# A change to a kernel

A Trainium2 kernel in raw Bass. Each change is traced through the code before it is run; then its result is given, and at the end why.

## The inputs

From the reference program:

~~~python
D_MODEL = 1024
BATCH = 1
SEQ = 256
DEPTH = 2
CHUNK = 64
N_MIXERS = 2
N_SSM_LAYERS = (DEPTH + N_MIXERS - 1) // N_MIXERS
N_ATTN_LAYERS = DEPTH // N_MIXERS
SSM_GROUP = 16
SSM_GROUPS = D_MODEL // SSM_GROUP
SSM_STATE = 64
DT_MIN = 1e-3
DT_MAX = 1e-1
DIFF_HEAD_DIM = 64
DIFF_HEADS = D_MODEL // (2 * DIFF_HEAD_DIM)
V_HEAD_DIM = 2 * DIFF_HEAD_DIM
ROPE_THETA = 10000.0
Q_BLOCK = 128
N_EXPERT_GROUPS = 4
EXPERTS_PER_GROUP = 8
TOP_K = 2
D_EXPERT = D_MODEL // 4
EPS = 1e-6
kernel_name = "hybrid_s5_diffattn_hiermoe_stream"
_drawn_inputs = setup_inputs
def setup_inputs(seed: int = 0) -> dict:
    key = jax.random.key(seed)
    ks = jax.random.split(key, 32)
    f32 = jnp.float32
    def nrm(k, shape, scale):
        return jax.random.normal(k, shape, f32) * scale
    NA, NB, L = N_SSM_LAYERS, N_ATTN_LAYERS, DEPTH
    G, P, HG = SSM_GROUPS, SSM_STATE, SSM_GROUP
    NG, NE, F = N_EXPERT_GROUPS, EXPERTS_PER_GROUP, D_EXPERT
    D = D_MODEL
    n_idx = jnp.arange(P, dtype=f32)
    return {
        'x': nrm(ks[0], (BATCH, SEQ, D), 1.0),
        'norm_mix_g': 1.0 + nrm(ks[1], (L, D), 0.02),
        'norm_ffn_g': 1.0 + nrm(ks[2], (L, D), 0.02),
        'final_norm_g': 1.0 + nrm(ks[3], (D,), 0.02),
        'ssm_w_in': nrm(ks[4], (NA, D, D), D ** -0.5),
        'ssm_lam_re': -0.5 + nrm(ks[5], (NA, G, P), 0.01),
        'ssm_lam_im': math.pi * n_idx + nrm(ks[6], (NA, G, P), 0.01),
        'ssm_log_dt': jax.random.uniform(ks[7], (NA, G), f32, math.log(DT_MIN), math.log(DT_MAX)),
        'ssm_b_re': nrm(ks[8], (NA, G, P, HG), (0.5 / HG) ** 0.5),
        'ssm_b_im': nrm(ks[9], (NA, G, P, HG), (0.5 / HG) ** 0.5),
        'ssm_c_re': nrm(ks[10], (NA, G, HG, P), (0.5 / P) ** 0.5),
        'ssm_c_im': nrm(ks[11], (NA, G, HG, P), (0.5 / P) ** 0.5),
        'ssm_d': nrm(ks[12], (NA, D), 1.0),
        'ssm_w_glu': nrm(ks[13], (NA, D, 2 * D), D ** -0.5),
        'attn_w_qkv': nrm(ks[14], (NB, D, 3 * D), D ** -0.5),
        'attn_lambda_q1': nrm(ks[15], (NB, DIFF_HEAD_DIM), 0.1),
        'attn_lambda_k1': nrm(ks[16], (NB, DIFF_HEAD_DIM), 0.1),
        'attn_lambda_q2': nrm(ks[17], (NB, DIFF_HEAD_DIM), 0.1),
        'attn_lambda_k2': nrm(ks[18], (NB, DIFF_HEAD_DIM), 0.1),
        'attn_subln_g': 1.0 + nrm(ks[19], (NB, V_HEAD_DIM), 0.02),
        'attn_w_o': nrm(ks[20], (NB, D, D), D ** -0.5),
        'moe_w_router_group': nrm(ks[21], (L, D, NG), D ** -0.5),
        'moe_b_router_group': nrm(ks[22], (L, NG), 0.01),
        'moe_w_router_expert': nrm(ks[23], (L, D, NG, NE), D ** -0.5),
        'moe_b_router_expert': nrm(ks[24], (L, NG, NE), 0.01),
        'moe_w_gate': nrm(ks[25], (L, NG, NE, D, F), D ** -0.5),
        'moe_w_up': nrm(ks[26], (L, NG, NE, D, F), D ** -0.5),
        'moe_w_down': nrm(ks[27], (L, NG, NE, F, D), F ** -0.5),
    }
def setup_inputs(seed=0):
    import zlib
    import numpy as np
    out = dict(_drawn_inputs(seed))
    spreads = {}
    factors = {'final_norm_g': 3.013, 'ssm_lam_re': 8.0, 'attn_subln_g': 3.108}
    for name, (base, spread) in spreads.items():
        noise = np.random.default_rng([zlib.crc32(name.encode()), seed]).standard_normal(out[name].shape)
        drawn = base * np.exp(spread * noise) if base else spread * noise
        out[name] = __import__('jax').numpy.asarray(drawn.astype(out[name].dtype))
    for name, factor in factors.items():
        out[name] = (out[name] * factor).astype(out[name].dtype)
    return out
~~~

## The kernel

This version passes the check below. Parts that the changes do not touch are left out, as marked.

~~~python
import math
from contextlib import ExitStack
import numpy as np
import concourse.bass as bass
from concourse import mybir
F32 = mybir.dt.float32
I32 = mybir.dt.int32
BF16 = mybir.dt.bfloat16
ALU = mybir.AluOpType
ACT = mybir.ActivationFunctionType
AX = mybir.AxisListType
P = 128
D = 1024
T = 256
TT = T // P
# ... lines 16 to 18 left out
M = T // SB
PAIRS = 32
PC = 32
OCT = 8
SEG = 8
# ... lines 24 to 27 left out
E = NG * NE
QE = 4
NQ = E // QE
SLOTS = 32
MAXPASS = T // SLOTS
# ... lines 33 to 49 left out
C_STEP = C_ROPE + TT * 4 * 32
C_UPTO = C_STEP + NQ * 7
C_TURN = C_UPTO + 9 * 8
C_N = C_TURN + 1
def slot_plan():
    dense = range(6 * NQ, 6 * NQ + 16)
    order, used, plan = [(s, None) for s in TURNS] + [(SPLIT, None), (SPLIT1, None)], list(DENSE), []
    for i in range(2 * 6 * NQ + 8):
        at = next(n for n, (s, _) in enumerate(order) if not (s == LATE and i in dense) and not (s == SPLIT and i >= 6 * NQ) and not (s == SPLIT1 and i <= 6 * NQ + 16))
        if i == 6 * NQ + 16:
            at = next(n for n, (s, _) in enumerate(order) if s == LATE)
        if i == 6 * NQ + 17:
            at = next(n for n, (s, _) in enumerate(order) if s == SPLIT1)
# ... lines 63 to 67 left out
def constants():
# ... lines 69 to 81 left out
    for tt in range(TT):
        c[:, C_ROPE + 128 * tt:C_ROPE + 128 * (tt + 1)] = rope[tt]
    c[:, C_STEP:C_STEP + NQ * 7] = np.tile(SLOTS * np.arange(1, 8), NQ)
# ... lines 85 to 92 left out
def build(nc, a, out):
    with ExitStack() as ctx:
        ctx.enter_context(nc.allow_non_contiguous_dma(reason="short runs of the small parameters"))
        def sb(name, shape, dt=F32):
            return ctx.enter_context(nc.sbuf_tensor(name, shape, dt))
        def sem(name):
            return ctx.enter_context(nc.semaphore(name))
        ring = sb("ring", [P, UNITS, UNIT])
        x = sb("x", [P, TT, D])
        xr = sb("xr", [P, TT, KD, P])
        hT = sb("hT", [P, KD, T])
        gains = sb("gains", [P, 2, D])
        con = sb("con", [P, C_N])
# ... lines 106 to 112 stand in the diff
        before = con[:, C_BEFORE:C_ONES].bitcast(BF16)
        ones = con[:, C_ONES:C_MINUS].bitcast(BF16)
        minus = con[:, C_MINUS:C_SLOT].bitcast(BF16)
        def part(off, n):
            return work[:, off:off + n]
        Fw = part(0, 4096).rearrange("p (r c) -> p r c", r=PAIRS)
        W2 = part(4096, 8192).rearrange("p (i r c) -> p i r c", i=2, r=PAIRS)
        X = part(12288, 64 * M).rearrange("p (i l r h) -> p i l r h", i=2, l=SEG, r=PAIRS)
# ... lines 121 to 134 left out
        assert o <= 18400
# ... lines 136 to 168 left out
        o += 1024
        sel = part(o, 128).bitcast(BF16).rearrange("p (a s) -> p a s", a=TT)
        o += 128
        scw = part(o, 256).rearrange("p (a s) -> p a s", a=TT)
# ... lines 173 to 180 stand in the diff
        lowest = part(o, 1024)
        o += 1024
        parts = [v.bitcast(BF16).rearrange("p (a k q) -> p a k q", a=TT, k=KD)
                 for v in (xr[:, 0, :, :].rearrange("p k q -> p (k q)"), xr[:, 1, :, :].rearrange("p k q -> p (k q)"), lowest)]
        scales = part(3072, 2 * P).rearrange("p (a n) -> p a n", a=TT)
        grow = part(18432, P)
        gq = part(18400, 4 * KD).rearrange("p (i k) -> p i k", i=4)
        BACK = ((4, 3), (6, 7))
        yy = part(o, 1024)
        o += 1024
        lg = part(o, 72).rearrange("p (a n) -> p a n", a=TT)
        o += 72
# ... lines 193 to 195 left out
        o += 72
        msk = part(o, 32).bitcast(BF16).rearrange("p (a e) -> p a e", a=TT)
        o += 64
        rt = part(o, 512)
# ... lines 200 to 206 stand in the diff
        osb = [part(7168, 1024), part(6144, 1024)]
        oT = part(0, 2048).rearrange("p (k t) -> p k t", k=KD)
        rope1 = part(8192, 512)
        rope2 = part(8704, 512)
# ... lines 211 to 223 left out
        s_d = sem("d_in")
        s_con, s_x, s_lam, s_bc, s_router, s_gain0, s_gains, s_gain, s_att = (
            sem(n) for n in ("con_in", "x_in", "lam_in", "bc_in", "router_in", "gain0_in", "gains_in", "gain_in", "att_in"))
        landed = [sem(f"landed{u}") for u in range(SLOTN)]
        out_done = sem("out_done")
        dstep, pstep = sem("dve_steps"), sem("pool_steps")
        squares, var_ready, root_ready, normed = (sem(n) for n in ("squares", "var_ready", "root_ready", "normed"))
        hT_psum, hT_ready, hT_late = sem("hT_psum"), sem("hT_ready"), sem("hT_late")
        g_psum, g_kept = sem("g_psum"), sem("g_kept")
        h_back, p0_ready, p1_ready, r1_done, r2_done = (sem(n) for n in ("h_back", "p0_ready", "p1_ready", "r1_done", "r2_done"))
        mixed = sem("mixed")
        dt_ready, er_ready, arg_ready, sin_ready = (sem(n) for n in ("dt_ready", "er_ready", "arg_ready", "sin_ready"))
        lam_ready, lam_psum, c_psum, c_ready = (sem(n) for n in ("lam_ready", "lam_psum", "c_psum", "c_ready"))
        cleared, half_clear, rest_clear, warm = sem("cleared"), sem("half_clear"), sem("rest_clear"), sem("warm")
        u_done, u4_ready, u4_late = sem("u_done"), sem("u4_ready"), sem("u4_late")
        w1_ready, w1_first, w2_ready, w1_turned, w1T_ready = (
            sem(n) for n in ("w1_ready", "w1_first", "w2_ready", "w1_turned", "w1T_ready"))
        part_ready = sem("part_ready")
        k_done, k_ready, f_ready, v_done = (sem(n) for n in ("k_done", "k_ready", "f_ready", "v_done"))
        v_kept_x, v_kept_late = sem("v_kept_x"), sem("v_kept_late")
        bbar_ready, block_b, pow_ready = sem("bbar_ready"), sem("block_b"), sem("pow_ready")
        state = sem("state")
        y_done, gelu_ready, g_turned, g_ready = (sem(n) for n in ("y_done", "gelu_ready", "g_turned", "g_ready"))
        glu_done, sig_ready, glu_prod = sem("glu_done"), sem("sig_ready"), sem("glu_prod")
        logits_done, gate_sub, gate_exp, mask_ready, pos_done, cum_ready = (
            sem(n) for n in ("logits_done", "gate_sub", "gate_exp", "mask_ready", "pos_done", "cum_ready"))
        sel_ready, scw_ready, gathered, xg_ready = (sem(n) for n in ("sel_ready", "scw_ready", "gathered", "xg_ready"))
        gate_done, gu_done, sil_ready, hid_ready, turned = (
            sem(n) for n in ("gate_done", "gu_done", "sil_ready", "hid_ready", "turned"))
# ... lines 253 to 258 stand in the diff
        lam_sum, lam_exp = sem("lam_sum"), sem("lam_exp")
        scores_done, peak_ready, exp_ready, att_ready, att_turned, attT_ready, av_done = (
            sem(n) for n in ("scores_done", "peak_ready", "exp_ready", "att_ready", "att_turned", "attT_ready", "av_done"))
        osq, ovar, oroot, o_ready, o_turned, oT_ready, wo_done = (
            sem(n) for n in ("osq", "ovar", "oroot", "o_ready", "o_turned", "oT_ready", "wo_done"))
        final_ready = sem("final_ready")
# ... lines 265 to 280 left out
        MOST = 2 * MAXPASS * NQ
        def passes_of(eng, l, q):
            return (eng.value_load(cum[l][0:1, q + NQ:q + NQ + 1], min_val=0, max_val=MOST),
# ... lines 284 to 289 stand in the diff
            quad, j = n // 4, n % 4
            ups = ps[:, b, :].rearrange("p (c h l s) -> p c l h s", c=2, l=SEG, s=SB)
            dst = U4[32 * j:32 * j + 32, :, :].rearrange("p (c a) (l h) -> p c a l h", a=4, l=SEG)[:, 2 * b:2 * b + 2, quad, :, :]
            return copy(dst, ups[32 * quad:32 * quad + 32, :, :, :, SB - 1 - j])
        def inputs_kept(copy, o, b):
            src = ps[:, 2 * (o % 2) + b, :].rearrange("p (r i l h) -> p i l r h", r=4, i=2, l=SEG)
            pr = slice(OCT * o + 4 * b, OCT * o + 4 * b + 4)
            for i in range(2):
                copy(X[:, i, 0, pr, 1:SEG], src[:, i, SEG - 1, :, 0:SEG - 1])
                ins = copy(X[:, i, 1:SEG, pr, :], src[:, i, 0:SEG - 1, :, :])
# ... lines 300 to 302 left out
        def _(sp):
# ... lines 304 to 311 left out
            for i, n in enumerate(("re", "im")):
# ... lines 313 to 322 left out
            def whole(l, q, j):
                i = unit(l, q, j)
                here, _ = landing(i)
# ... lines 326 to 329 left out
                if slot_of(i) in (SPLIT, SPLIT1):
                    for e in range(2):
                        sp.dma_start(halves[slot_of(i)][e], src[:, e, :]).then_inc(here, 16)
                else:
                    sp.dma_start(places[slot_of(i)].rearrange("p (e n) -> p e n", e=2), src).then_inc(here, 16)
            def glu(half, c):
                u = GLU_AT[half][c]
                src = a["ssm_w_glu"][0].rearrange("(k p) n -> p k n", k=KD)
                c0 = 1024 * half + 512 * c
# ... lines 339 to 361 left out
            through = {}
            def freed(i):
# ... lines 364 to 382 left out
                if j < 2:
                    sp.wait_ge(gate_done, through[l, q])
                elif j < 4:
                    sp.wait_ge(gu_done, through[l, q])
                else:
                    sp.wait_ge(down_done, through[l, q] * 2 + 1)
# ... lines 389 to 450 left out
        def _(act):
# ... lines 452 to 458 left out
            def square(tt, src):
                act.activation(xr[:, tt, :, :].rearrange("p k q -> p (k q)"), src, ACT.Square,
                               accum_out=small[:, 8 + tt:9 + tt]).then_inc(squares, 1)
            def keep_turned(i, banks):
                for b in range(2):
                    if i == 0:
                        act.wait_ge(hT_psum, b + 1)
                    for k in (2 * b, 2 * b + 1):
                        ins = act.activation(hT[:, k, :], ps[:, banks + b, 256 * (k % 2):256 * (k % 2) + 256], ACT.Copy,
                                             scale=gq[:, i, k:k + 1])
                    ins.then_inc(hT_ready, 1)
            def norm(first):
                act.activation(small[:, 40:41], con[:, C_TURN:C_TURN + 1], ACT.Sqrt)
                act.wait_ge(scat1, first)
                for tt in range(TT):
                    square(tt, total_S[tt])
                act.wait_ge(var_ready, VARS[4])
                act.activation(small[:, 12:14], small[:, 10:12], ACT.Sqrt).then_inc(root_ready, 1)
            def norm_raw(first):
                act.wait_ge(scat1, first)
                for tt in range(TT):
                    act.copy(x[:, tt, 512:1024], ps[:, 2 * tt + 1, :]).then_inc(x_late, 1)
# ... lines 481 to 492 left out
            def root_tile(i, tt):
                act.wait_ge(var_ready, VARS[i] + tt)
                act.activation(small[:, 12 + tt:13 + tt], small[:, 10 + tt:11 + tt], ACT.Sqrt).then_inc(root_ready, 1)
            def keep_tile(i, tt):
                act.wait_ge(hT_psum, TURNED[i] + tt)
                for k in range(4):
                    ins = act.activation(hT[:, k, tt * P:(tt + 1) * P], ps[:, TURN_AT[i][tt], P * k:P * k + P], ACT.Copy,
                                         scale=gq[:, i, k:k + 1])
# ... lines 501 to 507 left out
            act.activation(small[:, 12:14], small[:, 10:12], ACT.Sqrt).then_inc(root_ready, 1)
            act.wait_ge(s_lam, 48)
            act.activation(small[0:32, 2:4], small[0:32, 0:2], ACT.Exp).then_inc(dt_ready, 1)
# ... lines 511 to 513 left out
            act.copy(gq[:, 0, :], ps[:, 7, 0:KD]).then_inc(g_kept, 1)
# ... lines 515 to 523 left out
            for i in range(2):
                act.copy(Cc[:, i, :, :].rearrange("p r c -> p (r c)"), ps[:, 4 + i, :]).then_inc(c_ready, 1)
            act.wait_ge(cleared, 2)
            for i in range(2):
                for g in range(2):
                    h = slice(64 * g, 64 * g + 64)
                    act.activation(Cb[h, i, :, 16 * g:16 * g + 16], ps[h, 4 + i, :].rearrange("p (r c) -> p r c", r=PAIRS),
                                   ACT.Copy, scale=(-1.0 if i else 1.0)).then_inc(c_ready, 1)
            def stack_by(b, ns):
                act.wait_ge(u_done, 2 * b + 2)
                for n in ns:
                    stack(act.copy, b, n).then_inc(u4_ready, 1)
# ... lines 536 to 539 left out
            for i in range(2):
                for g in range(2):
                    h = slice(64 * g, 64 * g + 64)
                    act.copy(BB[i][h, :, 16 * g:16 * g + 16], Bb[h, i, :, :]).then_inc(block_b, 1)
            def first(o):
# ... lines 545 to 548 left out
                for i in range(2):
                    act.copy(W1[o % 2][:, i, :, 0, :], BB[i][:, OCT * o:OCT * o + OCT, :]).then_inc(w1_first, 1)
# ... lines 551 to 557 left out
            def keep_x(o):
                for b in range(2):
                    act.wait_ge(v_done, 2 * o + b + 1)
                    inputs_kept(act.copy, o, b).then_inc(v_kept_late, 1)
            def own(half):
                act.wait_ge(k_ready, half + 1)
                if half == 0:
                    act.wait_ge(cleared, 6)
                for j in range(SB):
                    for r in range(4):
                        kps = ps[32 * r:32 * r + 32, 6 + half, :].rearrange("p (q n) -> p q n", q=KD // 2)
                        dst = Fw[32 * j:32 * j + 32, 16 * half:16 * half + 16, :].rearrange("p (q a) n -> p q a n", a=4)
                        act.copy(dst[:, :, r, 32 * (3 - j):P], kps[:, :, 0:32 * (j + 1)]).then_inc(f_ready, 1)
# ... lines 571 to 595 left out
            def keep_g(o):
                act.wait_ge(g_turned, o + 1)
                for c in range(2):
                    ins = act.copy(gT[:, 2 * o + c, :].rearrange("p (h l s) -> p s l h", h=SEG, s=SB),
# ... lines 600 to 623 left out
            act.activation(small[:, 40:41], con[:, C_TURN:C_TURN + 1], ACT.Sqrt)
# ... lines 625 to 627 left out
            def moe(l):
                act.activation(small[:, 40:41], small[:, 41:42], ACT.Exp)
                banks = [(tt, b) for tt in range(TT) for b in range(2)]
                def keep_part(i, done, counter, n):
                    tt, b = banks[n]
                    act.wait_ge(done, 4 * l + n + 1)
                    act.copy(parts[i][:, tt, :, 64 * b:64 * b + 64],
# ... lines 635 to 637 left out
                act.activation(rt[:, 8:16], rt[:, 8:16], ACT.Exp).then_inc(gate_exp, 1)
# ... lines 639 to 641 left out
                act.activation(rt[:, 128:144], rt[:, 128:144], ACT.Exp).then_inc(gate_exp, 1)
# ... lines 643 to 647 left out
                def keep_gathered():
                    for k in range(4, KD):
                        ins = act.activation(xg[:, k, :], ps[:, 5, P * (k - 4):P * (k - 4) + P], ACT.Copy,
                                             scale=gq[:, 2 * l + 1, k:k + 1])
                    ins.then_inc(xg_ready, 1)
                act.wait_ge(gathered, 2 * first_item(act, l) + 2)
                keep_gathered()
# ... lines 655 to 672 stand in the diff
                dma(lam4[:, n, :], a["attn_lambda_" + name][0].partition_broadcast(P), s_att)
            dma(subg, a["attn_subln_g"][0].partition_broadcast(P), s_att)
            norm_raw(total + 1)
            act.wait_ge(lam_sum, 1)
            act.activation(asm[:, 2:4], asm[:, 0:2], ACT.Exp).then_inc(lam_exp, 1)
            def keep_v(tt):
                act.wait_ge(rope_ready, tt + 1)
                for c in range(4, 6):
                    act.wait_ge(qkv_done, 6 * tt + c + 1)
                    act.activation(vv[:, tt, 512 * c - 2048:512 * c - 1536], ps[:, c if tt == 0 else c % 2, :], ACT.Copy,
                                   scale=small[:, 14 + tt:15 + tt]).then_inc(v_kept, 1)
            def keep_qk(tt, c):
                act.wait_ge(qk_turned, 4 * tt + c + 1)
                act.copy(qk[:, 4 * c:4 * c + 4, tt * P:(tt + 1) * P],
                         ps[:, (6 if tt == 0 else 2) + c % 2, :].rearrange("p (h t) -> p h t", h=4)).then_inc(qkT_ready, 1)
            def soft(g):
# ... lines 689 to 694 left out
                for j in range(2):
                    for h in range(heads):
                        n = heads * j + h
                        act.activation(Pb[:, g % 2, j, keys * h:keys * h + keys], ps[:, sbank + j, keys * h:keys * h + keys],
                                       ACT.Exp, bias=row[:, 8 + n:9 + n], scale=DH ** -0.5,
                                       accum_out=row[:, 16 + n:17 + n]).then_inc(exp_ready, 1)
            def keep_att(g):
# ... lines 702 to 704 left out
                act.copy(atT[:, g % 2, :], ps[:, groups[g][4], :]).then_inc(attT_ready, 1)
            def keep_o(g):
# ... lines 707 to 711 left out
                act.copy(dst, ps[:, groups[g][5], 0:512 if g < 2 else 256]).then_inc(osq, 1)
# ... lines 713 to 716 left out
            def keep_oT(n):
# ... lines 718 to 722 left out
                act.copy(dst, src.rearrange("p (h t) -> p h t", t=P)).then_inc(oT_ready, 1)
# ... lines 724 to 760 left out
            keep_oT(5)
            keep_tile(3, 0)
            square_tile(1, 8)
# ... lines 764 to 770 stand in the diff
            def link(ins):
                count[0] += 1
                ins.then_inc(dstep, 1)
                dve.wait_ge(dstep, count[0])
            TTo, TS, STT, RED = dve.tensor_tensor, dve.tensor_scalar, dve.scalar_tensor_tensor, dve.tensor_reduce
            def norm(i):
                dve.wait_ge(squares, 2 * i + 2)
                TS(small[:, 10:12], small[:, 8:10], 1.0 / D, EPS, ALU.mult, ALU.add).then_inc(var_ready, 1)
                dve.wait_ge(root_ready, VARS[i])
                link(dve.reciprocal(small[:, 14:16], small[:, 12:14]))
                dve.wait_ge(s_gain, 16)
                for tt in range(TT):
                    STT(xr[:, tt, :, :].rearrange("p k q -> p (k q)"), total_S[tt], small[:, 14 + tt:15 + tt],
                        gains[:, 1, :], ALU.mult, ALU.mult).then_inc(final_ready, 1)
            def scale_tile(tt):
                TS(scales[:, tt, :], ident, small[:, 14 + tt:15 + tt], None, ALU.mult).then_inc(normed, 1)
# ... lines 787 to 791 left out
            def var_tile(i, tt):
                dve.wait_ge(squares, 2 * i + 1 + tt)
                TS(small[:, 10 + tt:11 + tt], small[:, 8 + tt:9 + tt], 1.0 / D, EPS, ALU.mult, ALU.add).then_inc(var_ready, 1)
            def norm_tile(i, tt):
                dve.wait_ge(root_ready, VARS[i] + tt)
                link(dve.reciprocal(small[:, 14 + tt:15 + tt], small[:, 12 + tt:13 + tt]))
# ... lines 798 to 802 left out
            dve.memset(small[:, 41:42], 1.0).then_inc(warm, 1)
            dve.sem_inc(hid_ready, 1)
# ... lines 805 to 810 left out
            TS(small[:, 10:12], small[:, 8:10], 1.0 / D, EPS, ALU.mult, ALU.add).then_inc(var_ready, 1)
            dve.wait_ge(root_ready, 1)
            link(dve.reciprocal(small[:, 14:16], small[:, 12:14]))
# ... lines 814 to 817 left out
            dtb = spread(small[0:32, 2:4], 2, 64)
# ... lines 819 to 822 left out
            link(TS(V(0), L(3), 1.0 / (2 * math.pi), MAGIC, ALU.mult, ALU.add))
            link(TS(V(0), V(0), -MAGIC, None, ALU.add))
# ... lines 825 to 929 left out
            def skips(half):
                dve.wait_ge(k_done, 2 * half + 2)
                taps = ps[:, 6 + half, :].rearrange("p (q n) -> p q n", q=KD // 2)[:, :, 0:PC]
                TTo(taps, taps, skip[:, 4 * half:4 * half + 4, :], ALU.add).then_inc(k_ready, 1)
# ... lines 934 to 1000 left out
            def moe(l):
                r = lambda off, n: rt[:, off:off + TT * n].rearrange("p (a n) -> p a n", a=TT)
                c2 = lambda off: rt[:, off:off + TT]
                r48 = lambda off: rt[:, off:off + 64].rearrange("p (a g e) -> p a g e", a=TT, g=NG)
                base = 0 if l == 0 else dve.value_load(cum[0][0:1, 2 * NQ:2 * NQ + 1], min_val=1, max_val=MOST)
                dve.wait_ge(s_router, 128)
                dve.wait_ge(logits_done, l + 1)
                for tt in range(TT):
                    ins = TS(lg[:, tt, :], ps[:, 5, 36 * tt:36 * tt + 36], small[:, 14 + tt:15 + tt], None, ALU.mult)
                link(ins)
                gl, el = lg[:, :, 0:NG], lg[:, :, NG:].rearrange("p a (g e) -> p a g e", g=NG)
                link(RED(c2(0), gl, AX.X, ALU.max))
                TTo(r(8, 4), gl, spread(c2(0), 2, NG), ALU.subtract).then_inc(gate_sub, 1)
# ... lines 1014 to 1018 left out
                link(RED(r(64, 8), r48(192).rearrange("p a g e -> p a e g"), AX.X, ALU.add))
                link(RED(c2(0), r(64, 8), AX.X, ALU.max))
                TTo(r(128, 8), r(64, 8), spread(c2(0), 2, NE), ALU.subtract).then_inc(gate_sub, 1)
                b48 = rb[:, l, NG:].rearrange("p (g e) -> p g e", g=NG)
                link(TTo(r48(192), spread(b48, 1, TT), gb, ALU.mult))
                link(RED(r(80, 8), r48(192).rearrange("p a g e -> p a e g"), AX.X, ALU.add))
                dve.wait_ge(gate_exp, 2 * l + 2)
                link(RED(c2(2), r(128, 8), AX.X, ALU.add))
# ... lines 1027 to 1042 left out
                def weigh(strip, builds):
                    dve.wait_ge(sel_ready, 2 * builds + 2)
                    for tt in range(TT):
                        TTo(sel4(scw)[:, tt], sel4(sel)[:, tt],
                            spread(comb[:, tt, strip], 2, SLOTS), ALU.mult).then_inc(scw_ready, 1)
                def strip_of(i):
                    return bass.ds(dve.value_load(items[0:1, bass.ds(i, 1)], min_val=0, max_val=E - QE), QE)
                def slots_of(i):
                    return bass.ds(dve.value_load(items[0:1, bass.ds(i + ITEMS, 1)], min_val=0, max_val=T) + C_SLOT, SLOTS)
# ... lines 1052 to 1055 left out
                RED(rt[:, 0:8], ps[:, 5, 192:224].rearrange("p (q e) -> p q e", q=NQ), AX.X, ALU.max)
                link(STT(slot1[:, :, 0:E], ps[:, 5, 128:192].rearrange("p (a e) -> p a e", a=TT), 1.0, msk, ALU.add, ALU.mult))
                if l == 1:
                    dve.wait_ge(scw_ready, 2 * base + 2)
# ... lines 1060 to 1066 stand in the diff
                link(TS(counts, counts, 1.0, None, ALU.add))
                link(TTo(over.rearrange("p (q s) -> p q s", q=9), spread(counts, 1, 9),
                         con[:, C_UPTO:C_UPTO + 72].rearrange("p (q s) -> p q s", q=9), ALU.mult))
# ... lines 1070 to 1076 stand in the diff
                dve.wait_ge(gathered, 2 * (base + l) + 2)
                keep_gathered()
                dve.wait_ge(gate_exp, 2 * l + 1)
                RED(c2(40), r(8, 4), AX.X, ALU.add)
# ... lines 1081 to 1083 left out
                RED(c2(2), r(64, 8), AX.X, ALU.add)
                link(RED(c2(44), r(32, 4), AX.X, ALU.add))
# ... lines 1086 to 1090 left out
                weigh(slice(0, QE), base + 2 * l)
                IT = rt[:, 256:256 + ITEMS * 8].rearrange("p (i q) -> p i q", i=ITEMS)
                at_i = con[:, C_SLOT:C_SLOT + ITEMS]
                starts = local[:, 1:NQ]
                link(dve.tensor_copy(items[:, 2 * ITEMS:], local[:, 0:NQ]))
                link(TTo(IT[:, :, 0:7], spread(at_i, 2, 7), spread(starts, 1, ITEMS), ALU.is_gt))
                link(RED(rt[:, 64:96], IT[:, :, 0:7], AX.X, ALU.add))
                link(TTo(IT[:, :, 0:7], IT[:, :, 0:7], spread(rt[:, 192:199], 1, ITEMS), ALU.mult))
                link(RED(rt[:, 128:160], IT[:, :, 0:7], AX.X, ALU.add))
                link(STT(rt[:, 128:160], at_i, -1.0, rt[:, 128:160], ALU.add, ALU.subtract))
                link(TS(items[:, 0:ITEMS], rt[:, 64:96], float(QE), None, ALU.mult))
                link(TS(items[:, ITEMS:2 * ITEMS], rt[:, 128:160], float(SLOTS), float(T), ALU.mult, ALU.min))
                strip1, slots1 = strip_of(1), slots_of(1)
                dve.wait_ge(scw_ready, 2 * (base + l) + 2)
                select(strip1, slots1)
# ... lines 1106 to 1111 stand in the diff
                        dve.wait_ge(sil_ready, n + 1)
# ... lines 1113 to 1126 stand in the diff
                if l == 0:
                    total = passes_through(dve, 0)
                    dve.wait_ge(scat1, total + 1)
                    for tt in range(TT):
                        dve.tensor_copy(x[:, tt, 0:512], ps[:, 2 * tt, :]).then_inc(x_new, 1)
                    keep_tile(2, 0)
                    for tt in range(TT):
                        var_tile(2, tt)
                        dve.wait_ge(root_ready, VARS[2] + tt)
                        link(dve.reciprocal(small[:, 14 + tt:15 + tt], small[:, 12 + tt:13 + tt]))
                        rope = con[:, C_ROPE + 128 * tt:C_ROPE + 128 * tt + 128]
                        link(TS(rope, rope, small[:, 14 + tt:15 + tt], None, ALU.mult))
# ... lines 1139 to 1146 left out
            RED(asm[:, 0:2], rope1[:, 0:128].rearrange("p (n c) -> p n c", n=2), AX.X, ALU.add).then_inc(lam_sum, 1)
            dve.wait_ge(lam_exp, 1)
            link(TTo(asm[:, 4:5], asm[:, 3:4], asm[:, 2:3], ALU.subtract))
            link(TS(asm[:, 4:5], asm[:, 4:5], -lambda_init, None, ALU.add))
            link(TS(subg, subg, 1.0 - lambda_init, None, ALU.mult))
# ... lines 1152 to 1167 left out
            def peak(g):
# ... lines 1169 to 1176 left out
                link(RED(row[:, 0:2 * heads].rearrange("p (j h) -> p j h", j=2), sv, AX.X, ALU.max))
                TS(row[:, 8:8 + 2 * heads], row[:, 0:2 * heads], -(DH ** -0.5), None, ALU.mult).then_inc(peak_ready, 1)
# ... lines 1179 to 1199 left out
            def var_o(n):
# ... lines 1201 to 1206 left out
                link(RED(ovars[:, cols], sqv, AX.X, ALU.add))
                TS(ovars[:, cols], ovars[:, cols], 1.0 / P, EPS, ALU.mult, ALU.add).then_inc(ovar, 1)
# ... lines 1209 to 1250 left out
            norm_o(4)
            keep_tile(3, 0)
            add_mix(2, 2)
            add_mix(3, 3)
# ... lines 1255 to 1260 stand in the diff
        def _(pe):
            mm = pe.matmul
            def by_k(tt):
                return x[:, tt, :].rearrange("p (q k) -> p k q", k=KD)
            def turn():
                pe.wait_ge(normed, 2)
                for b in range(4):
                    for k in (2 * b, 2 * b + 1):
                        for tt in range(TT):
                            ins = mm(ps[:, b, 256 * (k % 2) + P * tt:256 * (k % 2) + P * tt + P], x[:, tt, P * k:P * k + P],
                                     scales[:, tt, :], start=True, stop=True)
                    ins.then_inc(hT_psum, 1)
            def turn_tile(i, tt):
                for k in range(KD):
                    if k % 4 == 0:
                        pe.wait_ge(x_late if k else x_new, tt + 1)
                    ins = mm(ps[:, TURN_AT[i][tt] + k // 4, P * (k % 4):P * (k % 4) + P], x[:, tt, P * k:P * k + P], ident,
                             start=True, stop=True)
                ins.then_inc(hT_psum, 1)
            def turn_raw(i, tt, g):
                pe.wait_ge(mixed, 4 * (i // 2) + 2 * tt + g + 1)
                rows = slice(64 * g, 64 * g + 64)
                for k in range(KD):
                    ins = mm(ps[rows, TURN_AT[i][tt] + k // 4, P * (k % 4):P * (k % 4) + P], by_k(tt)[:, k, rows], ident,
# ... lines 1285 to 1287 left out
            def normed_rows(l, tt, b):
                pe.wait_ge(normed, 2 * l + 3 + tt)
                mm(ps[:, BACK[tt][b], :].rearrange("p (k q) -> p q k", k=KD), scales[:, tt, :],
                   x[:, tt, 512 * b:512 * b + 512].rearrange("p (q k) -> p q k", k=KD),
                   start=True, stop=False, skip_group_check=True).then_inc(h_back, 1)
            def logits(l, tt):
# ... lines 1294 to 1297 left out
                for k in range(KD):
                    ins = mm(ps[:, 5, 36 * tt:36 * tt + 36], hT[:, k, tt * P:(tt + 1) * P], wr[:, l, k, :],
# ... lines 1300 to 1302 left out
            for first in (turned, down_done, scat0, scat1):
# ... lines 1304 to 1306 left out
            pe.transpose(ps[:, 7, 0:KD], grow[0:KD, :], ident[0:KD, 0:KD]).then_inc(g_psum, 1)
            turn()
            def inputs(c):
# ... lines 1310 to 1313 left out
                for k in range(KD):
                    if c == 0 and k % 2 == 0:
                        pe.wait_ge(hT_ready if k < 4 else hT_late, k // 2 % 2 + 1)
                    ins = mm(ps[:, c // 2, 256 * (c % 2):256 * (c % 2) + 256], win[c // 4][:, k, P * (c % 4):P * (c % 4) + P],
                             hT[:, k, :], start=(k == 0), stop=(k == KD - 1))
                ins.then_inc(u_done, 1)
            def turn_params():
                pe.wait_ge(lam_ready, 1)
                pe.wait_ge(s_d, 16)
                for n in range(4):
                    pe.transpose(lam_ps[:, n, :], lam2[:, n + 1, :], ident[0:32, 0:32]).then_inc(lam_psum, 1)
                pe.transpose(ps[:, 3, 192:200], drep[0:8, :], ident[0:8, 0:8]).then_inc(lam_psum, 1)
# ... lines 1326 to 1399 left out
            def y(o):
# ... lines 1401 to 1410 left out
                for i in range(2):
                    for r in across:
                        ins = mm(rows(r), Xs[o][:, i, r, :], W2[:, i, OCT * o + r, :], start=False, stop=(i == 1),
                                 skip_group_check=True)
# ... lines 1415 to 1448 left out
            def residual(l, tt, half):
                pe.wait_ge(mixed, 4 * l + 2 + 2 * tt)
                return mm(ps[:, 2 * tt + half, :], ident, x[:, tt, 512 * half:512 * half + 512], start=True, stop=True)
            def moe(l):
# ... lines 1453 to 1455 left out
                def less(i, ready, done, n):
                    tt, b = banks[n]
                    pe.wait_ge(ready, 4 * l + n + 1)
                    mm(ps[:, BACK[tt][b], :].rearrange("p (k q) -> p k q", k=KD), minus, parts[i][:, tt, :, 64 * b:64 * b + 64],
                       start=False, stop=(i == 1), skip_group_check=True).then_inc(done, 1)
# ... lines 1461 to 1471 left out
                mm(ps[:, 5, 128:160], before, msk[:, 0, :], start=True, stop=True)
                mm(ps[:, 5, 160:192], before, msk[:, 1, :], start=True, stop=False)
                mm(ps[:, 5, 160:192], ones, msk[:, 0, :], start=False, stop=True)
                mm(ps[:, 5, 192:224], ones, msk[:, 0, :], start=True, stop=False)
                mm(ps[:, 5, 192:224], ones, msk[:, 1, :], start=False, stop=True).then_inc(pos_done, 1)
                def gather(ks):
                    for k in ks:
                        for tt in range(TT):
                            for i in range(3):
                                ins = mm(ps[:, 4 + k // 4, P * (k % 4):P * (k % 4) + P], parts[i][:, tt, k, :], sel[:, tt, :],
# ... lines 1482 to 1484 left out
                def wait_landed(q, j):
                    for e in range(2):
                        here, count = landing(unit(l, q, j + e))
                        pe.wait_ge(here, count)
                    return [slot_of(unit(l, q, j + e)) for e in range(2)]
                def project_pair(q, j, done):
                    slots = wait_landed(q, j)
                    for k in range(KD):
                        for e in range(QE):
                            s = slice(32 * e, 32 * e + 32)
                            ins = mm(ps[s, 6 + j // 2, 0:256], xg[:, k, s], pairs[slots[e // 2]][e % 2][:, k, :],
                                     start=(k == 0), stop=(k == KD - 1))
                    ins.then_inc(done, 1)
                def turn_hid(n):
# ... lines 1499 to 1508 stand in the diff
                residual(l, 1, 1).then_inc(x_free, 1)
# ... lines 1510 to 1526 stand in the diff
                                    s = slice(32 * e, 32 * e + 32)
                                    ins = mm(ps[s, 6 + half, :], hidT[:, P * k + 32 * e:P * k + 32 * e + 32],
# ... lines 1529 to 1540 stand in the diff
            turn_raw(1, 1, 0)
            glu(3, range(4, KD))
            logits(0, 0)
            turn_raw(1, 1, 1)
# ... lines 1545 to 1547 left out
            def project(tt, c):
                slot = slot_of(unit(0, NQ, c))
                pe.wait_ge(*landing(unit(0, NQ, c)))
# ... lines 1551 to 1557 left out
                for k in range(KD):
                    ins = mm(ps[:, c if tt == 0 else c % 2, :], hT[:, k, tt * P:(tt + 1) * P], win[slot][:, k, :],
                             start=(k == 0), stop=(k == KD - 1))
                ins.then_inc(qkv_done, 1)
            def turn_qk(tt, c):
# ... lines 1563 to 1566 left out
                for h in range(4):
                    ins = pe.transpose(ps[:, (6 if tt == 0 else 2) + c % 2, P * h:P * h + P], nat[:, c % 2, P * h:P * h + P], ident)
                ins.then_inc(qk_turned, 1)
            def scores(g):
# ... lines 1571 to 1575 left out
                for h in range(heads):
                    for j in range(2):
                        s = slice(64 * j, 64 * j + 64)
                        ins = mm(ps[:, sbank + j, keys * h:keys * h + keys], qk[s, h0 + h, b * P:(b + 1) * P],
                                 qk[s, 8 + h0 + h, 0:keys], start=True, stop=True)
                ins.then_inc(scores_done, 1)
            def turn_att(g):
# ... lines 1583 to 1585 left out
                for n in range(4):
                    ins = pe.transpose(ps[:, groups[g][4], P * n:P * n + P], at[:, P * n:P * n + P], ident)
# ... lines 1588 to 1608 left out
            def out_proj(c, bank):
                slot = slot_of(unit(0, NQ, 6 + c))
                pe.wait_ge(*landing(unit(0, NQ, 6 + c)))
# ... lines 1612 to 1706 left out
~~~

## The check

Each version is built for the chip and then run in the instruction-level simulator with its race detector on. The run must end, and the outputs must be finite and agree with the reference within bounds. A version can fail by a data race, a semaphore race, a deadlock, NaN or inf, wrong values, a read of memory that it has not written, or a refusal by the build. The simulator fills memory that was never written with NaN and refuses most reads of bytes that still belong to an earlier tile.

## Change 1, to the kernel above

~~~diff
--- before.py
+++ after.py
@@ -106,7 +106,7 @@
         wr = sb("wr", [P, 2, KD, NG + E])
         rb = sb("rb", [P, 2, NG + E])
         small = sb("small", [P, 64])
-        cum = [sb(f"cum{l}", [P, 17], I32) for l in range(2)]
+        cum = [sb(f"cum{l}", [P, 17 + 9 * l], I32) for l in range(2)]
         work = sb("work", [P, 18560])
         ps = ctx.enter_context(nc.psum_tensor("ps", [P, 8, 512], F32))
         ident = con[:, C_ID:C_ID + P]
@@ -173,8 +173,7 @@
         o += 256
         sil = part(o, 256)
         o += 256
-        hid = part(o, 256)
-        o += 256
+        hid = sil
         turned_both = part(o, 512)
         hidT, swT = turned_both[:, 0:256], turned_both[:, 256:512]
         o += 512
@@ -200,7 +199,14 @@
         o += 512
         items = part(o, 2 * ITEMS + NQ).bitcast(I32)
         o += 2 * ITEMS + NQ
-        assert o <= 6112
+        Y_HI = o
+        y_hi, y_mid = part(o, 512).bitcast(BF16), part(o + 512, 512).bitcast(BF16)
+        o += 1024
+        def low_half(half):
+            return yy[:, 512 * half:512 * half + 256].bitcast(BF16)
+        selT = swT[:, 0:128].bitcast(BF16)
+        wcol = small[:, 21:22]
+        assert o <= 6112, o
         qk = part(0, 4096).rearrange("p (h t) -> p h t", h=16)
         vv = part(4096, 2048).rearrange("p (a n) -> p a n", a=TT)
         nat = part(6144, 1024).rearrange("p (b n) -> p b n", b=2)
@@ -253,6 +259,8 @@
         down_done, y0_ready, y1_ready, scat0, scat1 = (
             sem(n) for n in ("down_done", "y0_ready", "y1_ready", "scat0", "scat1"))
         back_ready, x_new, x_free = sem("back_ready"), sem("x_new"), sem("x_free")
+        w_kept, hi_ready, rest_ready, mid_ready, split_ready = (
+            sem(n) for n in ("w_kept", "hi_ready", "rest_ready", "mid_ready", "split_ready"))
         x_late, rope_ready = sem("x_late"), sem("rope_ready")
         qkv_done, qkv_kept, v_kept, qk_turned, qkT_ready = (
             sem(n) for n in ("qkv_done", "qkv_kept", "v_kept", "qk_turned", "qkT_ready"))
@@ -284,6 +292,8 @@
                     eng.value_load(cum[l][0:1, q:q + 1], min_val=1, max_val=MAXPASS))
         def passes_through(eng, l, q=NQ - 1):
             return eng.value_load(cum[l][0:1, NQ + q + 1:NQ + q + 2], min_val=1, max_val=MOST)
+        def passes_since(eng, q):
+            return eng.value_load(cum[1][0:1, 17 + q:18 + q], min_val=0, max_val=MAXPASS * NQ)
         def first_item(eng, l):
             return 0 if l == 0 else eng.value_load(cum[0][0:1, 2 * NQ:2 * NQ + 1], min_val=1, max_val=MOST) + 1
         def stack(copy, b, n):
@@ -655,18 +665,37 @@
                 act.wait_ge(cum_ready, l + 1)
                 for q in range(NQ):
                     n0, passes = passes_of(act, l, q)
+                    if l == 1:
+                        m0 = passes_since(act, q)
                     with act.Fori(0, passes) as p:
                         n = n0 + p
                         act.wait_ge(gate_done, n + 1)
                         act.wait_ge(hid_ready, n + 1)
-                        act.activation(sil, ps[:, 6, 0:256], ACT.Silu).then_inc(sil_ready, 1)
+                        act.activation(sil.rearrange("s (k p) -> s p k", k=2), ps[:, 6, 0:256].rearrange("s (p k) -> s p k", k=2),
+                                       ACT.Silu).then_inc(sil_ready, 1)
                         act.wait_ge(turned, n + 2)
-                        act.wait_ge(scat1, n + 1)
-                        act.copy(turned_both, ps[:, 7, :]).then_inc(back_ready, 1)
+                        if l == 0:
+                            act.wait_ge(scat1, n + 1)
+                            act.copy(turned_both, ps[:, 7, :]).then_inc(back_ready, 1)
+                        else:
+                            act.copy(hidT, ps[:, 7, 0:256]).then_inc(back_ready, 1)
                         act.wait_ge(gathered, 2 * n + 2 * l + 4)
                         keep_gathered()
-                        act.wait_ge(down_done, 2 * n + 3)
-                        act.copy(yy[:, 512:1024], ps[:, 7, :]).then_inc(y1_ready, 1)
+                        if l == 0:
+                            act.wait_ge(down_done, 2 * n + 3)
+                            act.copy(yy[:, 512:1024], ps[:, 7, :]).then_inc(y1_ready, 1)
+                        else:
+                            m = m0 + p
+                            act.wait_ge(y0_ready, n + 1)
+                            act.copy(y_hi[:, 0:512], yy[:, 0:512]).then_inc(hi_ready, 1)
+                            act.wait_ge(w_kept, m + 1)
+                            act.wait_ge(down_done, 2 * n + 3)
+                            act.activation(yy[:, 512:1024], ps[:, 7, :], ACT.Copy, scale=wcol).then_inc(y1_ready, 1)
+                            act.wait_ge(y1_ready, n + 1)
+                            act.copy(y_hi[:, 512:1024], yy[:, 512:1024]).then_inc(hi_ready, 1)
+                            for half in range(2):
+                                act.wait_ge(rest_ready, 2 * m + half + 1)
+                                act.copy(y_mid[:, 512 * half:512 * half + 512], yy[:, 512 * half:512 * half + 512]).then_inc(mid_ready, 1)
                 return passes_through(act, l)
             total = moe(0)
             for n, name in enumerate(("q1", "k1", "q2", "k2")):
@@ -764,7 +793,7 @@
             root_tile(3, 1)
             keep_tile(3, 1)
             total = moe(1)
-            norm(total + 1)
+            norm(total + 2)
         @block.vector
         def _(dve):
             count = [0]
@@ -1060,7 +1089,7 @@
                 select(slice(0, QE), slice(C_SLOT, C_SLOT + SLOTS))
                 most, steps, over = rt[:, 0:8], rt[:, 256:312], rt[:, 320:392]
                 counts, through = rt[:, 192:200], rt[:, 200:209]
-                local = through if l == 0 else rt[:, 212:221]
+                local = through if l == 0 else rt[:, 209:218]
                 link(TTo(steps.rearrange("p (q s) -> p q s", q=NQ), spread(most, 2, 7),
                          con[:, C_STEP:C_STEP + 56].rearrange("p (q s) -> p q s", q=NQ), ALU.is_gt))
                 link(RED(counts, steps.rearrange("p (q s) -> p q s", q=NQ), AX.X, ALU.add))
@@ -1070,7 +1099,7 @@
                 link(RED(local, over.rearrange("p (q s) -> p q s", q=9), AX.X, ALU.add))
                 if l == 1:
                     link(TS(through, local, small[:, 20:21], None, ALU.add))
-                link(dve.tensor_copy(cum[l][:, 0:17], rt[:, 192:209]))
+                link(dve.tensor_copy(cum[l][:], rt[:, 192:209 + 9 * l]))
                 if l == 0:
                     link(dve.tensor_copy(small[:, 20:21], rt[:, 208:209]))
                 dve.sem_inc(cum_ready, 1)
@@ -1106,6 +1135,8 @@
                 for q in range(NQ):
                     n0, passes = passes_of(dve, l, q)
                     i0 = dve.value_load(items[0:1, 2 * ITEMS + q:2 * ITEMS + q + 1], min_val=0, max_val=ITEMS - MAXPASS - 2)
+                    if l == 1:
+                        m0 = passes_since(dve, q)
                     with dve.Fori(0, passes) as p:
                         n = n0 + p
                         i = i0 + p
@@ -1113,14 +1144,33 @@
                         dve.wait_ge(gu_done, n + 1)
                         dve.wait_ge(turned, n + 1)
                         TTo(hid.rearrange("s (k p) -> s p k", k=2), ps[:, 7, 0:256].rearrange("s (p k) -> s p k", k=2),
-                            sil.rearrange("s (p k) -> s p k", k=2), ALU.mult).then_inc(hid_ready, 1)
+                            sil.rearrange("s (k p) -> s p k", k=2), ALU.mult).then_inc(hid_ready, 1)
                         dve.wait_ge(gathered, 2 * n + 2 * l + 3)
                         keep_gathered()
                         strip1, strip2, slots2 = strip_of(i + 1), strip_of(i + 2), slots_of(i + 2)
-                        dve.wait_ge(down_done, 2 * n + 2)
-                        dve.wait_ge(scat0, n + 1)
-                        dve.tensor_copy(yy[:, 0:512], ps[:, 6, :]).then_inc(y0_ready, 1)
-                        weigh(strip1, n + 2 * l + 1)
+                        if l == 0:
+                            dve.wait_ge(down_done, 2 * n + 2)
+                            dve.wait_ge(scat0, n + 1)
+                            dve.tensor_copy(yy[:, 0:512], ps[:, 6, :]).then_inc(y0_ready, 1)
+                            weigh(strip1, n + 2 * l + 1)
+                        else:
+                            m = m0 + p
+                            dve.wait_ge(turned, n + 2)
+                            TS(selT, ps[:, 6, 0:256], 0.0, None, ALU.is_gt)
+                            RED(wcol, ps[:, 6, 0:256], AX.X, ALU.add).then_inc(w_kept, 1)
+                            weigh(strip1, n + 2 * l + 1)
+                            dve.wait_ge(w_kept, m + 1)
+                            dve.wait_ge(down_done, 2 * n + 2)
+                            TS(yy[:, 0:512], ps[:, 6, :], wcol, None, ALU.mult).then_inc(y0_ready, 1)
+                            for half in range(2):
+                                here = yy[:, 512 * half:512 * half + 512]
+                                dve.wait_ge(y1_ready if half else y0_ready, n + 1)
+                                dve.wait_ge(hi_ready, 2 * m + half + 1)
+                                TTo(here, here, y_hi[:, 512 * half:512 * half + 512], ALU.subtract).then_inc(rest_ready, 1)
+                            for half in range(2):
+                                here = yy[:, 512 * half:512 * half + 512]
+                                dve.wait_ge(mid_ready, 2 * m + half + 1)
+                                TTo(low_half(half), here, y_mid[:, 512 * half:512 * half + 512], ALU.subtract).then_inc(split_ready, 1)
                         dve.wait_ge(gathered, 2 * n + 2 * l + 4)
                         dve.wait_ge(scw_ready, 2 * n + 2 * l + 4)
                         select(strip2, slots2)
@@ -1255,6 +1305,9 @@
             var_tile(3, 1)
             norm_tile(3, 1)
             keep_tile(3, 1)
+            dve.memset(part(Y_HI, 1024), 0.0)
+            dve.memset(yy, 0.0)
+            dve.memset(swT, 0.0).then_inc(split_ready, 2)
             moe(1)
             norm(4)
         @block.tensor
@@ -1499,10 +1552,18 @@
                     pe.wait_ge(scw_ready, 2 * n + 2 * l + 2)
                     pe.wait_ge(hid_ready, n + 2)
                     for tt in range(TT):
-                        pe.transpose(ps[:, 7, 256 + P * tt:256 + P * tt + P], scw[:, tt, :], ident)
+                        pe.transpose(ps[:, 6, P * tt:P * tt + P] if l else ps[:, 7, 256 + P * tt:256 + P * tt + P], scw[:, tt, :], ident)
                     for k in range(2):
                         ins = pe.transpose(ps[:, 7, P * k:P * k + P], hid[:, P * k:P * k + P], ident)
                     ins.then_inc(turned, 1)
+                def scatter_parts(m):
+                    pe.wait_ge(split_ready, 2 * m + 2)
+                    for half, scat in enumerate((scat0, scat1)):
+                        for tt in range(TT):
+                            for i, v in enumerate((y_hi, y_mid, None)):
+                                ins = mm(ps[:, 2 * tt + half, :], selT[:, P * tt:P * tt + P], low_half(half) if i == 2 else v[:, 512 * half:512 * half + 512],
+                                         start=False, stop=(i == 2), skip_group_check=True)
+                        ins.then_inc(scat, 1)
                 pe.wait_ge(part_ready, 4 * l + 4)
                 pe.wait_ge(sel_ready, 2 * (first_item(pe, l) + l) + 2)
                 gather(range(KD))
@@ -1510,17 +1571,27 @@
                 pe.wait_ge(cum_ready, l + 1)
                 for q in range(NQ):
                     n0, passes = passes_of(pe, l, q)
+                    if l == 1:
+                        m0 = passes_since(pe, q)
                     with pe.Fori(0, passes) as p:
                         n = n0 + p
                         pe.wait_ge(xg_ready, 2 * n + 2 * l + 2)
+                        if l == 1:
+                            pe.wait_ge(y0_ready, n)
                         project_pair(q, 0, gate_done)
+                        if l == 1:
+                            pe.wait_ge(y1_ready, n)
                         project_pair(q, 2, gu_done)
+                        if l == 1:
+                            scatter_parts(m0 + p)
                         pe.wait_ge(sel_ready, 2 * n + 4 * l + 4)
                         gather(range(4))
                         turn_hid(n)
                         gather(range(4, KD))
                         slots = wait_landed(q, 4)
                         pe.wait_ge(back_ready, n + 1)
+                        if l == 1:
+                            pe.wait_ge(w_kept, m0 + p + 1)
                         for half in range(2):
                             for k in range(2):
                                 for e in range(QE):
@@ -1529,12 +1600,15 @@
                                              downs[slots[e // 2]][e % 2][:, k, 512 * half:512 * half + 512],
                                              start=(k == 0), stop=(k == 1))
                             ins.then_inc(down_done, 1)
-                        for half, (y_here, scat) in enumerate(((y0_ready, scat0), (y1_ready, scat1))):
-                            pe.wait_ge(y_here, n + 1)
-                            for tt in range(TT):
-                                ins = mm(ps[:, 2 * tt + half, :], swT[:, P * tt:P * tt + P],
-                                         yy[:, 512 * half:512 * half + 512], start=False, stop=True, skip_group_check=True)
-                            ins.then_inc(scat, 1)
+                        if l == 0:
+                            for half, (y_here, scat) in enumerate(((y0_ready, scat0), (y1_ready, scat1))):
+                                pe.wait_ge(y_here, n + 1)
+                                for tt in range(TT):
+                                    ins = mm(ps[:, 2 * tt + half, :], swT[:, P * tt:P * tt + P],
+                                             yy[:, 512 * half:512 * half + 512], start=False, stop=True, skip_group_check=True)
+                                ins.then_inc(scat, 1)
+                if l == 1:
+                    scatter_parts(passes_since(pe, NQ))
             turn_raw(1, 0, 0)
             turn_raw(1, 0, 1)
             glu(3, range(4))
~~~

### Trace

1. The hunks in order.
- `cum[1]` grows from 17 to 26 int32 columns.
- `hid = sil` replaces a separate 256-column buffer.
- `Y_HI = o`, `y_hi`, `y_mid` (512 words each, viewed as 1024 bf16), `low_half`, `selT` (first 128 words of `swT` as 256 bf16) and `wcol = small[:, 21:22]` appear.
- Semaphores `w_kept, hi_ready, rest_ready, mid_ready, split_ready` and the helper `passes_since` are added.
- ScalarE: the Silu layout is permuted; layer 1 copies only `hidT`, scales bank 7 by `wcol`, and makes `y_hi`, `y_mid`. `norm(total + 2)` replaces `norm(total + 1)`.
- VectorE: `local` moves to `rt[:, 209:218]`, `cum` is copied in full, and the layer-1 branch makes `selT`, `wcol` and the three-way split. Three memsets precede `moe(1)`.
- TensorE: `scw` transposes go to bank 6 when `l` is 1, `scatter_parts` lags by one pass, and waits are added.

2. Space. Removing `hid` frees 256 words and the split takes 1024, a net 768, under `assert o <= 6112, o`. The offset at the start of these parts is in left-out lines, so the total cannot be formed. `small[:, 21:22]`: printed uses are 0 to 3, 8 to 15, 20, 40, 41. No printed use of 21 clashes.

3. `cum` columns. `rt[:, 192:218]` for layer 1 is counts 192:200, through 200:209, local 209:218, which is 26 columns and equals 17 + 9. For layer 0 it is 192:209, 17 columns. `passes_since(q)` reads column 17 + q, which is `local[q]`; `passes_of` reads `q + NQ` = 8 + q, which is `through[q]`. At `q = NQ` the column is 25, the last one, so the total of layer 1. `through = local + small[:, 20]`, so `n = base + m`, with `m` counted from 0. Later, `rt[:, 192:199]` is used in the IT multiply as counts, unchanged. `starts = local[:, 1:NQ]` reads 210:217; IT occupies `rt[:, 256:...]`; 128:160 and 64:96 are elsewhere. `over` at 320:392 is not overlapped by `local`. Columns 209 to 217 lie beside the old 212 to 220; nothing printed writes 209 to 211 otherwise.

4. `hid = sil` in place. ScalarE now writes `sil` with `sil.rearrange("s (k p) -> s p k", k=2)` from `(p k)`, so `sil` holds k-major order. VectorE's instruction writes `hid.rearrange("s (k p) -> s p k")` but still reads `sil.rearrange("s (p k) -> s p k", k=2)`. Is the printed operand view changed? The hunk's minus and plus lines read alike: `sil.rearrange("s (p k) -> s p k", k=2), ALU.mult)`. The after text therefore leaves the second operand at `(p k)`.

5. Follow the values. With 256 columns, k = 2, p = 128. ScalarE puts silu(gate[2p + k]) at `sil[128k + p]`. The multiply, for element (p, k), reads `ps[:, 7, 128k' ...]`: the up operand's view is `"s (p k) -> s p k"`, so up[2p + k]. The `sil` operand at `(p k)` reads `sil[2p + k]`, which holds silu(gate[2·((2p+k) mod 128) + (2p+k) div 128]). For p = 1, k = 0 this is `sil[2]` = silu(gate[4]), multiplied by up[2]. For p = 0, k = 1 it is `sil[1]` = silu(gate[2]) with up[1]. The pairing is wrong except at fixed points such as element 0 and element 255.

6. The hazard of in-place writing as well. Elements go in order (p, k): (0,0) writes `hid[0]`, (0,1) reads `sil[1]` and writes `hid[128]`, (1,0) reads `sil[2]` and writes `hid[1]`. When p = 64, k = 0, the read is `sil[128]`, which the second element has already overwritten on a streaming engine. A simulator that evaluates a whole operand first would still give the mis-pairing of step 5. Either way the result is finite, not NaN: both operands were written before.

7. Could the permutation be undone elsewhere? The down weights are consumed through `hidT[:, P*k + 32*e ...]` against `downs[...][:, k, ...]`, and `hid` is written in the same `(k p)` form as the passing version. The up operand keeps `(p k)`. Nothing printed permutes the gate's columns alone: `project_pair` uses `pairs[...][:, k, :]` for both j, unchanged. The gate-up pairing is therefore broken in both layers, since the ScalarE and VectorE lines stand outside any `if l`.

8. Ordering of `sil`. Silu for pass n waits `hid_ready >= n + 1` (one initial increment). The next Silu overwrites `hid` while `turn_hid` reads it? Silu of n + 1 also needs `gate_done`, `n + 2`, issued by the PE after `turn_hid(n)`, and matmuls complete in program order. ScalarE has already waited `turned >= n + 2` in pass n, which closes it.

9. Layer 1 bank 6. `turn_hid` transposes `scw` into bank 6 columns 0:256 after `project_pair(q, 0)`; Silu's read of that bank is ordered by `hid_ready >= n + 2`, since the multiply waits `sil_ready`. VectorE reads bank 6 after `turned >= n + 2`; down projection half 0 overwrites it after `w_kept >= m + 1`. `w_kept` is on the RED, which follows the `TS` to `selT` on the same queue, so both reads have been done. Bank 7: `back_ready >= n + 1` before the down half 1. The next gate projection waits `y0_ready >= n + 1`, and the next up projection `y1_ready >= n + 1`.

10. The split's counts. `split_ready` gets 2 from the swT memset; trip m = 0 waits 2 and scatters zeros, releasing `scat0`, `scat1`. Each trip adds 2, so trip 1 waits 4, and the closing `scatter_parts(passes_since(pe, NQ))` waits 2·total + 2. Scatters in layer 1 number its total + 1; with layer 0's scatters and the one initial increment this makes the `total + 2` of `norm`, whose total counts the passes of both layers. Memsets of `part(Y_HI, 1024)` and `yy` precede swT's on one in-order queue, so zeros exist before the first read. `selT` rewrite at trip m waits `turned >= n + 2`, which follows `scatter_parts(m)` in PE order. `y_hi` rewrite by ScalarE follows `y0_ready >= n + 1`, itself after that same `turned`.

11. Legality. `low_half` writes bf16 over the first half of the fp32 `here` that the same instruction reads: output element i lands at byte 2i, behind the read at byte 4i, so ascending order is safe; `tensor_tensor` has no 2-port mode. bf16 matmul operands pair bf16 `selT` with bf16 parts. `wcol` is [P, 1] fp32. Selection by `is_gt 0` times the row sum recovers the single weight per slot, provided the weights are positive.

12. Weighing. The waits and counts on the printed lines close, and no deadlock or race emerges. The one fault is certain on every schedule: the multiply reads `sil` with `"s (p k) -> s p k"` after it has been stored in `(k p)` order and shared with `hid`. Gate and up columns are mismatched for nearly all 256 hidden units of every expert, in both layers. The values stay finite and the MoE contribution is wholly wrong, so the forecast is a wrong-values failure.

Verdict before the run: it gives wrong values (chance of passing: 4 in 100).

### Result

The version failed with a data race.

~~~text
RaceCondition: Single-core race (core 0)
WRITE(work) without proper synchronization with prior op WRITE(work) which is DVE instruction #604, but this WRITE is only synchronized with DVE instructions through #603.
Prior Instruction I-4285 : DVE TensorScalarPtr wait:S[dve_steps]>=304 out=[dt.float32@work_set+3200:[[18560, 128], [1, 128]]] in=[dt.float32@con_set:[[1025, 128], [1, 128]], dt.float32@small_set+15:[[64, 128], [1, 1]]] op0=AluOpType.mult reverse0=False op1=AluOpType.bypass reverse1=False apply_transpose=False is_tensor_scalar_addr=False is_scalar_tensor_tensor=False is_tensor_tensor_scan=False negate_second_output=False  update:S[normed]++1
Current Instruction I-4289 : DVE Memset out=[dt.float32@work_set+3200:[[18560, 128], [1, 1024]]] mode=Const constant=0 
~~~

## Trying a fix

The message reports a vector memset of 1024 words from `work` offset 3200 against an unordered write by `scale_tile` at the same offset, instruction #604. `scales = part(3072, 2 * P)` keeps its second tile at 3200. Removing `hid` moves `yy` down by 256 words, so it likely starts at 3200 instead of 3456. The new `dve.memset(yy, 0.0)` stands before `moe(1)` and follows that `scale_tile` with no wait that covers it. Ordering the two writes alone would not do: the memset would erase scales that `normed_rows` still has to read. The zeros are needed only by the first `scatter_parts`. The repair moves all three memsets behind layer 1's first `gathered` wait, which follows those matmuls in TensorE order. Separating the buffers instead needs 128 more words, or moving others.

~~~diff
--- before.py
+++ after.py
@@ -1105,4 +1105,8 @@
                 dve.sem_inc(cum_ready, 1)
                 dve.wait_ge(gathered, 2 * (base + l) + 2)
+                if l == 1:
+                    dve.memset(part(Y_HI, 1024), 0.0)
+                    dve.memset(yy, 0.0)
+                    dve.memset(swT, 0.0).then_inc(split_ready, 2)
                 keep_gathered()
                 dve.wait_ge(gate_exp, 2 * l + 1)
@@ -1306,7 +1310,4 @@
             norm_tile(3, 1)
             keep_tile(3, 1)
-            dve.memset(part(Y_HI, 1024), 0.0)
-            dve.memset(yy, 0.0)
-            dve.memset(swT, 0.0).then_inc(split_ready, 2)
             moe(1)
             norm(4)
~~~

TensorE raises `gathered` after `normed_rows` has consumed `scales`, so the wait orders both the old write and its reads before the memset. No deadlock arises: the first gather needs no `split_ready`, and the first `scatter_parts` waits for the same 2 as before. Space and counts are unchanged. The remaining risk is a fault that the race hid, in the values of the in-place `hid`, which had not been compared, or in the bf16 overwrite of `yy` or the three-part scatter, which the check had not reached. Chance of passing: 77 in 100.

The patched version passed the check.

The run confirms that the reported pair is gone and that no second fault shows; the patched version was not run on a chip. The patch cures the fault. It gives up clearing before layer 1's routing work. Only `yy` overlapped `scales`, so the `Y_HI` clear could have stayed; the `swT` clear carries the `split_ready` increment and belongs last. "which follows those matmuls in TensorE order" rests partly on left-out call sites of `normed_rows`.

## Why change 1 failed

The deciding rule comes from the message: on VectorE a write over another write needs a wait or an explicit drain that covers it, though both are on one engine. The message puts the cleared `yy` at 3200, where `lowest` ends. Before the change, with the 256 words of `hid` ahead of it, `lowest` ran from 2432 to 3456, so `scales` lay wholly inside it, and no clear stood between `keep_tile(3, 1)` and `moe(1)`.

On a chip, `normed_rows` reads `scales` on TensorE with no printed line holding the clear behind it. The Trainium skill's architecture page calls unsynchronized access a real hazard: likely harm, not run.

The trace in hindsight. Step 2 stopped at "the total cannot be formed", and step 10 checked that the zeros come before their first read without asking what still lived there. No step compared the moved `yy` with the fixed `scales = part(3072, 2 * P)`.

The printed increments bound it. 1024 + 128 + 256 + 256 + 512 + 1024 puts `yy` at 3200 or above. From its start on, 1024 + 72 + 72 + 64 + 512 + 72 + 1024 = 2840 words must end by 6112, so it starts at 3272 or below. Either end overlaps 3072 to 3328.

Steps 4 to 7 and 12 go wrong over the multiply. A diff marks no line that "read alike", and the patched version leaves the Silu and multiply lines untouched and passes with values that agree. The supposed mis-pairing is a misreading. Step 12's "no deadlock or race emerges" is refuted by the message. Step 3's "nothing printed writes 209 to 211 otherwise" is false too, though harmless: the earlier `link(TTo(r48(192), spread(b48, 1, TT), gb, ALU.mult))` writes `rt` 192 to 256.

To carry over. When a change removes or adds words in a running-offset layout, recompute every later buffer against the buffers at fixed offsets; then, for each new clear, list what was last written there and which wait covers that write and its readers.
